# A change to a kernel

A Trainium2 kernel in raw Bass. Each change is traced through the code before it is run; then its result is given, and at the end why.

## The inputs

From the reference program:

~~~python
D_MODEL = 1024
BATCH = 1
SEQ = 512
DEPTH = 1
DEC_BATCH = 8
DEC_SEQ = 8
PAST_LEN = 4096
PAGE_SIZE = 128
PLE_DIM = 256
MIX_WIDTH = D_MODEL
MLSTM_WIDTH = MIX_WIDTH // 2
MLSTM_HEADS = 4
MLSTM_DH = MLSTM_WIDTH // MLSTM_HEADS
MLSTM_CHUNK = 64
POOL_WIDTH = MIX_WIDTH - MLSTM_WIDTH
POOL_WINDOWS = (2, 4, 8, 16)
POOL_GROUPS = len(POOL_WINDOWS)
POOL_GDIM = POOL_WIDTH // POOL_GROUPS
POOL_BUF = max(POOL_WINDOWS) - 1
IN_COLS = 4 * MLSTM_WIDTH + 2 * MLSTM_HEADS + POOL_WIDTH
N_EXPERTS = 64
TOP_K = 8
N_EXPERT_GROUPS = 8
TOPK_GROUPS = 4
EXPERT_FF = 256
SHARED_FF = 256
ROUTED_SCALE = 2.5
MOE_BLOCK = 1024
NORM_EPS = 1e-6
kernel_name = "hymba_mlstm_pool_moe_ple_step"
~~~

The reference program's inputs, by name, type and shape:

~~~text
x_prompt: float32 [1, 512, 1024]
x_sample: float32 [8, 8, 1024]
p_prompt: float32 [1, 1, 512, 256]
p_sample: float32 [1, 8, 8, 256]
state_C: float32 [1, 8, 4, 128, 128]
state_n: float32 [1, 8, 4, 128]
state_m: float32 [1, 8, 4]
state_pool: float32 [1, 8, 15, 512]
norm_mix_g: float32 [1, 1024]
w_in: float32 [1, 1024, 2568]
b_igate: float32 [1, 4]
b_fgate: float32 [1, 4]
head_norm_g: float32 [1, 512]
w_pool: float32 [1, 4, 128, 128]
pool_scale: float32 [1, 512]
w_out: float32 [1, 1024, 1024]
norm_ffn_g: float32 [1, 1024]
router_w: float32 [1, 1024, 64]
router_bias: float32 [1, 64]
ex_w1: float32 [1, 64, 1024, 256]
ex_w3: float32 [1, 64, 1024, 256]
ex_w2: float32 [1, 64, 256, 1024]
sh_w1: float32 [1, 1024, 256]
sh_w3: float32 [1, 1024, 256]
sh_w2: float32 [1, 256, 1024]
norm_ple_g: float32 [1, 1024]
w_ple_gate: float32 [1, 1024, 1024]
w_ple_proj: float32 [1, 256, 1024]
final_norm_g: float32 [1024]
~~~

## The kernel

This version passes the check below. Parts that the changes do not touch are left out, as marked.

~~~python
from contextlib import ExitStack
import concourse.bass as bass
from concourse import mybir
F32 = mybir.dt.float32
I32 = mybir.dt.int32
BF16 = mybir.dt.bfloat16
ALU = mybir.AluOpType
ACT = mybir.ActivationFunctionType
AX = mybir.AxisListType
P = 128
EPS = 1e-6
NEG = -1e30
# ... lines 13 to 15 left out
def psum_groups(NT, H, KH):
# ... lines 17 to 29 left out
    for h in range(H):
        g += [(("S", h, j), "v") for j in range(4)]
# ... lines 32 to 52 left out
    g += [(("shT", 1), "s"), (("ord",), "v"), (("sh", 2), "s"), (("pk", 0), "v"), (("shT", 4), "s")]
    g += [(("pT", i), "s") for i in range(NT)]
    g += [(("pk", 1), "v"), (("sh", 3), "s"), (("shT", 2), "s"), (("pk", 2), "v"), (("shT", 3), "s")]
# ... lines 56 to 67 left out
def expert_steps(kinds):
    steps, p = [], 0
    for kind in kinds:
        if kind == "S":
            steps.append(("S", (p,), 0))
            p += 1
        elif kind == "Q":
            steps.append(("Q", (p, p + 1), 0))
# ... lines 76 to 80 left out
def decoder_step(nc, x_prompt, x_sample, p_prompt, p_sample, state_C, state_n, state_m, state_pool,
# ... lines 82 to 86 left out
    _, SEQ, DM = x_prompt.shape
    NB, DS, _ = x_sample.shape
    H = state_C.shape[2]
    NE = ex_w1.shape[1]
    FF = ex_w1.shape[3]
    PLE = p_prompt.shape[3]
    R = state_pool.shape[2]
    NP_ = SEQ // P
    NT = NP_ + 1
# ... lines 96 to 120 left out
    for n, (_, places, _) in enumerate(HALF):
        for p in places:
# ... lines 123 to 125 left out
    for p in range(5, HP + 5):
        was = holds[HOMES[p % HP]]
        REFILL[ENDS[was]].append(p)
        holds[HOMES[p % HP]] = p if p < HP else p - HP
    assert sorted(ENDS) == list(range(HP)) and sum(map(len, REFILL.values())) == HP
    LANES = {"S": 4, "P": 3, "Q": 2}
# ... lines 132 to 135 left out
    TE = NE + 7
    assert (SEQ, NS, DM, H, NE, FF, PLE, R) == (512, 64, 1024, 4, 64, 256, 256, 15)
    STORES = 1 + 1 + NB + 2 + 1 + NB + 2
    BLK = [0]
    for j in range(NP_):
        BLK.append(BLK[-1] + SEQ - P * j)
    ctx = ExitStack()
    with ctx:
        def sb(name, shape, dt=F32):
            return ctx.enter_context(nc.sbuf_tensor(name, shape, dt))
        def sem(name):
            return ctx.enter_context(nc.semaphore(name))
# ... lines 148 to 152 left out
        y_dram = nc.dram_tensor("y_dram", [K * T + 2, DM], F32).ap()
# ... lines 154 to 158 left out
        ring = sb("ring", [P, 2, KT * 512])
# ... lines 160 to 165 left out
        before = sb("before", [P, P], BF16)
        onesb = sb("onesb", [P, P], BF16)
        onesf = sb("onesf", [P, P])
        iotaf = sb("iotaf", [P, P])
        iotaq = sb("iotaq", [P, 4])
        iotam, iotar = sb("iotam", [P, 3]), sb("iotar", [P, 2])
        pairs = sb("pairs", [P, NS])
        order = sb("order", [1, NE + 8], I32)
# ... lines 174 to 193 left out
        def carve(phase, n, at=None):
            if at is None:
                at = used[phase]
                used[phase] += n
                assert used[phase] <= ARENA
            return arena[:, at:at + n], at
        def mx(n):
            return carve("mixer", n)[0]
        def ex(n):
            return carve("experts", n)[0]
        def over(at, n):
            return carve("mixer", n, at)[0]
# ... lines 206 to 234 left out
        a_row, M_row, m_row = (mx(T)[0:H, :] for _ in range(3))
# ... lines 236 to 262 left out
        homes = [ex(WORDS + 2 * DM) for _ in range(2)]
# ... lines 264 to 268 left out
        NC = 5 * NT
        xgT_raw, xgT_at = carve("experts", 2 * DM)
        xgT = [xgT_raw[:, DM * k:DM * k + DM].rearrange("p (c t) -> p c t", t=P) for k in range(2)]
        np_w = ex(NE)[0:1, :]
        ex(2 * K * DM - TE * NC - used["experts"])
        table = ex(TE * NC).rearrange("p (e c) -> p e c", c=NC)
        tmod = table[:, :, 0:NT]
        tquo = table[:, :, NT:2 * NT]
        tpick = table[:, :, 2 * NT:NC].bitcast(BF16).rearrange("p e (i c) -> p e i c", c=6)
        xg = [ex(DM) for _ in range(2)]
        lower = ex(NG * NG).rearrange("p (a b) -> p a b", b=NG)
        top = ex(NT * K).rearrange("p (i k) -> p i k", k=K)
        ids, key_col, rank_col = (ex(1)[0:NE, :] for _ in range(3))
        revs = ex(NE)[0:NE, :]
        sh_at = anat_at - 2 * KT * FF
        assert used["experts"] <= sh_at and sh_at >= nb_at + H * DE
        og = [arena[:, sh_at + DM * k:sh_at + DM * k + DM] for k in range(2)]
        sw13 = arena[:, sh_at:anat_at].rearrange("p (w c f) -> p w c f", w=2, f=FF)
        ex(anat_at - used["experts"])
        hs = ex(FF)
        hh = ex(FF)
        hu = ex(FF)
        hT = ex(2 * P).rearrange("p (c t) -> p c t", t=P)
        cols = [ex(NC) for _ in range(2)]
        match32 = [ex(NT * P // 2).bitcast(BF16).rearrange("p (i q j) -> p i q j", q=4, j=32) for _ in range(2)]
        inq = [ex(NT * 4).rearrange("p (i a) -> p i a", a=4) for _ in range(2)]
        valq = [ex(NT * 4 * 6 // 2).bitcast(BF16).rearrange("p (i a c) -> p i a c", a=4, c=6) for _ in range(2)]
        picked = ex(4 * 6).rearrange("p (a c) -> p a c", c=6)
# ... lines 297 to 305 stand in the diff
        selb = ex(NT * NE // 2).bitcast(BF16).rearrange("p (i e) -> p i e", e=NE)
        sc_, bi_, t1_ = (g_a[:, NT * NE * k:NT * NE * (k + 1)].rearrange("p (i e) -> p i e", e=NE) for k in range(3))
        rbias = g_a[:, 3 * NT * NE:3 * NT * NE + NE]
        sw2 = arena[:, sh_at + 2 * DM:sh_at + 4 * DM].rearrange("p (c n) -> p c n", n=DM)
        ptile = mixpj[:, 0:NT * PLE].rearrange("p (i n) -> p i n", n=PLE)
        sel_at = DM // 2
        t2_, sel_, gt_ = (xgT_raw[:, sel_at + NT * NE * k:sel_at + NT * NE * (k + 1)].rearrange("p (i e) -> p i e", e=NE)
                          for k in range(3))
        gs_ = xgT_raw[:, sel_at + 3 * NT * NE:sel_at + 3 * NT * NE + 8 * NT * NG].rearrange(
            "p (k i g) -> p k i g", i=NT, g=NG)
        assert sel_at + 3 * NT * NE + 8 * NT * NG <= 2 * DM and KT * (T + NE) <= NT * DM
        assert xgT_at + sel_at >= v_at and xgT_at + 2 * DM <= nb_at and NT * PLE <= WORDS
        hTs = [mixpj[:, WORDS + 2 * P * i:WORDS + 2 * P * (i + 1)] for i in range(3)] + [
            xT_flat[:, WORDS:WORDS + 2 * P], mixpj[:, WORDS + 6 * P:WORDS + 6 * P + 2 * NS]]
        hTs = [t.rearrange("p (c t) -> p c t", c=2) for t in hTs]
        rw = mixpj[:, KT * T:KT * T + KT * NE].rearrange("p (c e) -> p c e", e=NE)
        QS = NB * (NS + DS)
        qws = [xT_flat[:, QS * h:QS * h + QS] for h in range(H)]
        qwd = xT_flat[:, 0:H * QS].rearrange("p (h b s) -> p h b s", h=H, s=NS + DS)[:, :, :, 0:DS]
        w_pj = arena[:, sh_at + 2 * DM:sh_at + 4 * DM].rearrange("p (c h n) -> p c h n", c=2, h=2)
        pTp = g_a[:, 0:2 * SEQ].rearrange("p (c t) -> p c t", t=SEQ)
        pTs = pTs_raw[:, :].rearrange("p (c t) -> p c t", t=NS)
        def pT(i):
            return pTp[:, :, P * i:P * i + P] if i < NP_ else pTs
        place32 = [c[:, 0:NT] for c in cols]
        placeq = [c[:, NT:2 * NT] for c in cols]
        pick6 = [c[:, 2 * NT:NC].bitcast(BF16).rearrange("p (i c) -> p i c", i=NT) for c in cols]
# ... lines 333 to 346 left out
        bank = [ctx.enter_context(nc.psum_tensor(f"bank{k}", [P, 512], F32)) for k in range(8)]
# ... lines 348 to 355 left out
        filled = sem("filled")
# ... lines 357 to 381 left out
        s_colx, s_inqx = sem("s_colx"), sem("s_inqx")
        s_gather = [sem("s_gather0"), sem("s_gather1")]
        s_scatter = [sem("s_scatter0"), sem("s_scatter1")]
        (s_cols, s_inq, s_onehot, s_index, s_picked, s_gate, s_h, s_xgT, s_out1, s_silu, s_hT, s_out0,
         s_psel, s_mm1, s_pht, s_mm2) = (sem(n) for n in (
             "s_cols", "s_inq", "s_onehot", "s_index", "s_picked", "s_gate", "s_h", "s_xgT", "s_out1", "s_silu",
             "s_hT", "s_out0", "s_psel", "s_mm1", "s_pht", "s_mm2"))
# ... lines 389 to 396 left out
        AT = {key: n for n, (key, _) in enumerate(GROUPS)}
# ... lines 398 to 401 left out
        def free_bank(pe, *key):
# ... lines 403 to 406 left out
            return bank[g % 8]
        def full_bank(eng, *key):
            eng.wait_ge(filled, AT[key] + 1)
            return bank[AT[key] % 8]
        def after(eng, *key):
            eng.wait_ge(filled, AT[key] + 1)
        def wait_drained(eng, *key):
            e, n = ORD[key]
            eng.wait_ge(drained[e], n)
        progress = {"v": 0, "s": 0}
        def drain(e, ins, *key):
            progress[e] += 1
            assert ORD[key] == (e, progress[e]), (key, ORD[key], progress[e])
            ins.then_inc(drained[e], 1)
        CH = ["q", "k", "u", "v", "o", "wo0", "wo1", "gt0", "gt1"]
        wcol0 = {"q": 0, "k": MW, "v": 2 * MW, "o": 3 * MW, "u": 4 * MW + 2 * H}
        LAST = {"q": ("q", 3, 1), "k": ("k", 3, 1), "u": ("u", 3, 1), "v": ("v", 4), "o": ("o", 3),
                "wo0": ("wo", 4, 0), "wo1": ("wo", 4, 0)}
        def chunk(name):
            return ring[:, CH.index(name) % 2, :]
        def chunk_in(eng, name):
            c = CH.index(name)
            eng.wait_ge(s_ring[c % 2], 16 * (c // 2 + 1))
        def kind(j):
            return HALF[j % HS][0]
        def shares(j):
            return kind(j) != "S"
        def places(j):
# ... lines 435 to 440 stand in the diff
            return HOMES[p % HP]
        def loads_before(p):
            q = p % HP
            return p // HP * LOADS[home(p)] + HOMES[0:q].count(home(p))
# ... lines 445 to 451 stand in the diff
        @block.sync
        def _(sp):
            xin = [x_prompt[0, P * i:P * i + P, :] for i in range(NP_)] + [x_sample.rearrange("b t d -> (b t) d")]
            sp.dma_start(x[:, 0, :], xin[0]).then_inc(s_x[0], 16)
            sp.dma_start(g1_row[:, :], norm_mix_g[0].rearrange("(c p) -> c p", p=P)).then_inc(s_ga, 16)
            for i in range(1, NT):
                sp.dma_start(x[0:ROWS[i], i, :], xin[i]).then_inc(s_x[i], 16)
            wi = w_in[0].rearrange("(c p) n -> p c n", p=P)
            sp.wait_ge(s_const, 1)
            sp.dma_start(wg[:, :, 0:H], wi[:, :, 4 * MW:4 * MW + H]).then_inc(s_wg, 16)
            sp.dma_start(wg[:, :, 32:32 + H], wi[:, :, 4 * MW + H:4 * MW + 2 * H]).then_inc(s_wg, 16)
            def load_chunk(name):
                c = CH.index(name)
                if c >= 2:
                    after(sp, *LAST[CH[c - 2]])
                if name in wcol0:
                    n0 = wcol0[name]
                    dst, src = chunk(name).rearrange("p (c n) -> p c n", n=512), wi[:, :, n0:n0 + 512]
                elif name[:2] == "wo":
                    n0 = 512 * int(name[2])
                    dst = chunk(name).rearrange("p (c n) -> p c n", n=512)
                    src = w_out[0].rearrange("(c p) n -> p c n", p=P)[:, :, n0:n0 + 512]
                else:
                    n0 = 512 * int(name[2])
                    dst = chunk(name).rearrange("p (c n) -> p c n", n=512)
# ... lines 477 to 547 left out
            def load13(k, e):
                for w, src in enumerate((ex_w1, ex_w3)):
                    sp.dma_start(w13[k][:, w],
                                 src[0, bass.ds(e, 1)].rearrange("a (p c) f -> p (a c) f", c=KT)).then_inc(s_w13[k], 16)
            def load2(k, e):
                sp.dma_start(w2s[k], ex_w2[0, bass.ds(e, 1)].rearrange("a (p c) n -> p (a c) n", c=2)
                             ).then_inc(s_w2[k], 16)
            def expert(m):
                return sp.value_load(order[0:1, bass.ds(m, 1)], min_val=0, max_val=NE - 1)
# ... lines 557 to 574 left out
            e, f = expert(3), expert(4)
# ... lines 576 to 584 left out
            def half_pass(done, place, stop):
                e = {}
                for n in range(HS + 1):
                    now = [p for p in REFILL[n] if p < stop] if n < HS else []
                    then = [p for p in REFILL[n - 1] if p < stop] if n else []
                    for p in now:
                        e[p] = expert(place(p))
                    if now:
                        sp.wait_ge(s_mm1, done + (n + 1))
                    for p in now:
                        load13(HOMES[p % HP], e[p])
                    if then:
                        sp.wait_ge(s_mm2, done + n)
# ... lines 598 to 639 left out
        def _(pool):
# ... lines 641 to 708 left out
            pool.tensor_copy(iotaf[:, :], iotai)
            for c in range(4):
                pool.memset(iotaq[:, c:c + 1], float(c))
            for c in range(3):
                pool.memset(iotam[:, c:c + 1], float(c))
            for c in range(2):
                pool.memset(iotar[:, c:c + 1], float(c))
# ... lines 716 to 733 left out
            for g in range(H):
# ... lines 735 to 739 left out
                at = 0
                for k in range(g + 1):
                    w = 1 << k
                    dst = wsum[:, k % 2, :]
                    at += w
                    ins = pool.tensor_tensor(dst[:, at:EXT], src[:, at:EXT], src[:, at - w:EXT - w], ALU.add)
# ... lines 746 to 760 left out
            pool.tensor_tensor(Ds, Ds, bd.unsqueeze(1).to_broadcast([NS, H, NS]), ALU.mult).then_inc(s_msks, 1)
            def root(n, r, i0, i1):
                pool.wait_ge(s_var, n + 1)
                nh = neg_half[0:r, :].unsqueeze(2).to_broadcast([r, i1 - i0, H])
# ... lines 765 to 791 left out
            for what, ps, _ in HALF:
                if what != "P":
                    for p in ps:
                        pool.memset(np_w[:, p:NE:HP], 4.0 / LANES[what])
            pool.tensor_copy(tpick[:, :, :, 0], partf[:, :].unsqueeze(1).to_broadcast([P, TE, NT]))
            pool.tensor_copy(tpick[:, :, :, 1], tilef[:, :].unsqueeze(1).to_broadcast([P, TE, NT]))
            pool.memset(xg[0], 0.0)
            link(pool.memset(xg[1], 0.0))
            RANKS = {"S": FIXED - 1, "P": FIXED + 1, "Q": NE - HP // 16 * 6}
            in_half = {"S": 2, "P": 24, "Q": 6}
            count = {"S": 0, "P": 0, "Q": 0}
            ranks = rank_i.rearrange("p (h q) -> p h q", h=2)
            for what, ps, n in HALF:
                if n == 0:
                    run = 4 if what == "P" else len(ps)
                    at = min(ps)
                    ins = pool.iota(ranks[:, :, at:at + run], pattern=[[in_half[what], 2], [1, run]],
# ... lines 809 to 816 left out
            pool.tensor_copy(rank_row, rank_i)
# ... lines 818 to 835 left out
            def gather(at, j):
                b, k = j % 2, depth(j)
                pool.wait_ge(s_index, at)
                wait_on_its_own()
                for a in range(4):
                    pool.indirect_dma_start(xg[b][:, 256 * a:256 * a + 256], None, xs_quarter,
                                            bass.IndirectOffsetOnAxis(slot[k][:, a:a + 1], 0),
# ... lines 843 to 848 left out
            with pool.Fori(0, passes, 1) as r:
                def scatter(base, j):
# ... lines 851 to 854 left out
                    pool.indirect_dma_start(y_dram, bass.IndirectOffsetOnAxis(outrow[b][:, 0:1], 0),
# ... lines 856 to 879 left out
        def _(act):
# ... lines 881 to 1018 left out
            with act.Fori(0, passes, 1) as r:
                def out(base, half, j):
# ... lines 1021 to 1023 left out
                    act.copy(og[b][:, 0:512], bank[5][:, :]).then_inc(s_out0, 1)
                def step(base, half, j, first=False):
                    act.wait_ge(s_mm1, base + (j + 1))
                    act.activation(hs, bank[2][:, 0:FF], ACT.Silu).then_inc(s_silu, 1)
# ... lines 1028 to 1030 left out
                    act.copy(hT, bank[4][:, 0:2 * P].rearrange("p (c t) -> p c t", t=P)).then_inc(s_hT, 1)
# ... lines 1032 to 1094 left out
        def _(dve):
# ... lines 1096 to 1121 left out
            for i in range(NT):
                r = ROWS[i]
                for n in range(2):
                    b = full_bank(dve, "x1T", i, n)
                    drain("v", dve.tensor_tensor(
                        xT[:, 4 * n:4 * n + 4, tok(i)], b[:, :].rearrange("p (c t) -> p c t", t=P)[:, :, 0:r],
                        g1[:, 4 * n:4 * n + 4].unsqueeze(2).to_broadcast([P, 4, r]), ALU.mult), "x1T", i, n)
# ... lines 1129 to 1153 left out
            m0b = m0row.unsqueeze(2).to_broadcast([H, NB, DS])
# ... lines 1155 to 1230 left out
            for h in range(H):
# ... lines 1232 to 1240 left out
                for j in range(NP_):
                    b = full_bank(dve, "S", h, j)
                    dve.wait_ge(s_msk, NP_ * h + j + 1)
                    drain("v", dve.tensor_tensor(PT[:, BLK[j]:BLK[j + 1]], b[:, 0:SEQ - P * j],
                                                 D[:, BLK[j]:BLK[j + 1]], ALU.mult), "S", h, j)
                wait_drained(dve, "S", h, NP_ - 1)
# ... lines 1247 to 1261 left out
            def weighted_k(h):
# ... lines 1263 to 1265 left out
                drain("v", dve.tensor_tensor(kw[:, h % 2], b[:, :].rearrange("p (j d) -> p j d", d=P),
                                             wcol[:, :, h:h + 1].to_broadcast([P, NP_, P]), ALU.mult), "kn", h)
            def state_v(h):
                if h:
                    after(dve, "C", h - 1, 2)
                dve.tensor_tensor(Vb[0:NS], v[0:NS, NP_, h, :].unsqueeze(1).to_broadcast([NS, NB, DE]),
                                  Ds[:, h, DS - 1:NS:DS].unsqueeze(2).to_broadcast([NS, NB, DE]), ALU.mult
# ... lines 1273 to 1282 left out
            def head_out(i):
# ... lines 1284 to 1288 left out
                link(dve.tensor_tensor(hb.rearrange("p (h d) -> p h d", d=P), (nb[:, i] if i < NP_ else nbs)[:, :, 0:P],
                                       fac[0:r, 5, i, :].unsqueeze(2).to_broadcast([r, H, P]), ALU.mult))
                dve.scalar_tensor_tensor(out=hb, in0=so[0:r, i, :], scalar=1.0, in1=hb, op0=ALU.add, op1=ALU.mult
                                         ).then_inc(s_ha, 1)
            def turn_ha(i):
                b = full_bank(dve, "haT", i)
                r = ROWS[i]
                drain("v", dve.tensor_tensor(
                    mixT[:, 0:H, tok(i)], b[:, :].rearrange("p (h t) -> p h t", t=P)[:, :, 0:r],
                    hn_g.unsqueeze(2).to_broadcast([P, H, r]), ALU.mult), "haT", i)
# ... lines 1299 to 1321 left out
            for k in range(2):
# ... lines 1323 to 1325 left out
                dve.tensor_tensor(Ds[:, hh2, :], ms[0:NS, :, 0:NS],
                                  anat[0:NS, 0, NP_, hh2].unsqueeze(2).to_broadcast([NS, 2, NS]), ALU.subtract)
# ... lines 1328 to 1394 left out
            def choose_groups(q):
                def spread(t):
                    return flat(t).unsqueeze(2).to_broadcast([P, q.n * NG, NG])
# ... lines 1398 to 1401 left out
                link(dve.tensor_tensor(q.bi, q.sc, rbias.unsqueeze(1).to_broadcast([P, q.n, NE]), ALU.add))
                link(dve.tensor_reduce(flat(q.g[0]), by_group(q.bi), AX.X, ALU.max))
                link(dve.tensor_tensor(by_group(q.t1), by_group(q.bi), spread(q.g[0]), ALU.is_equal))
# ... lines 1405 to 1412 left out
                for i in range(q.n):
                    s = q.g[3][:, i, :]
                    row_a = s.unsqueeze(2).to_broadcast([P, NG, NG])
                    row_b = s.unsqueeze(1).to_broadcast([P, NG, NG])
                    dve.tensor_tensor(q.t1[:, i, :].rearrange("p (a b) -> p a b", b=NG), row_b, row_a, ALU.is_gt)
                    dve.tensor_tensor(q.t2[:, i, :].rearrange("p (a b) -> p a b", b=NG), row_b, row_a, ALU.is_equal)
                link(dve.memset(small[0:1, 30:31], 0.0))
                low = lower.rearrange("p a b -> p (a b)").unsqueeze(1).to_broadcast([P, q.n, NE])
# ... lines 1421 to 1440 left out
            def weigh(q):
                link(dve.tensor_reduce(q.g[7][:, :, 0], q.gt, AX.X, ALU.add))
                link(dve.reciprocal(q.g[7][:, :, 1], q.g[7][:, :, 0]))
                link(dve.tensor_tensor(q.gt, q.gt, q.g[7][:, :, 1:2].to_broadcast([P, q.n, NE]), ALU.mult))
# ... lines 1445 to 1462 left out
            choose_groups(late)
            choose_experts(late)
            weigh(late)
            dve.wait_ge(s_const, 5)
            b = full_bank(dve, "pos")
            count = b[0:NE, NT * NE:(NT + 1) * NE]
            link(dve.scalar_tensor_tensor(out=keys, in0=count, scalar=float(NE), in1=revs, op0=ALU.mult, op1=ALU.add))
            link(dve.tensor_tensor(hits, keys, ident[0:NE, 0:NE], ALU.mult))
            link(dve.tensor_reduce(key_col, hits, AX.X, ALU.add))
            link(dve.tensor_scalar(hits, keys, key_col, None, ALU.is_gt))
            link(dve.tensor_reduce(rank_col, hits, AX.X, ALU.add))
            dve.tensor_scalar(hits, rank_row, rank_col, None, ALU.is_equal).then_inc(s_order, 1)
            pos = b[:, 0:NT * NE].rearrange("p (i e) -> p i e", e=NE)
            dve.scalar_tensor_tensor(out=t1_, in0=pos, scalar=1.0, in1=sel_, op0=ALU.add, op1=ALU.mult)
            drain("v", dve.tensor_reduce(np_f[0:1, 0:1], b[0:1, NT * NE:(NT + 1) * NE], AX.X, ALU.max), "pos")
            wait_drained(dve, "pos")
            place_i, quo_i = sc_.bitcast(I32), bi_.bitcast(I32)
            link(dve.tensor_scalar(place_i, t1_, -1.0, None, ALU.add))
            link(dve.tensor_single_scalar(quo_i, place_i, 5, ALU.arith_shift_right))
            link(dve.tensor_copy(tquo[:, 0:NE, :].rearrange("p e i -> p i e"), quo_i))
            link(dve.tensor_single_scalar(quo_i, place_i, 31, ALU.bitwise_and))
            link(dve.tensor_copy(tmod[:, 0:NE, :].rearrange("p e i -> p i e"), quo_i))
            b = full_bank(dve, "ord")
            dve.tensor_scalar(order[0:1, 0:NE], b[0:1, 0:NE], 0.25, None, ALU.add).then_inc(s_order, 1)
            drain("v", dve.tensor_scalar(np_k[:, :], b[0:1, NE:2 * NE], 0.25, None, ALU.add), "ord")
# ... lines 1488 to 1502 stand in the diff
                dve.tensor_tensor(match32[b].rearrange("p i q j -> p i (q j)"),
# ... lines 1504 to 1535 stand in the diff
                dve.wait_ge(s_token, at)
                dve.tensor_scalar(slot[k][:, :], token[k % 2][:, :], 0.5, quarter[:, 0:1], ALU.mult, ALU.add
                                  ).then_inc(s_index, 1)
                dve.wait_ge(s_picked, at)
                dve.tensor_reduce(rowf[k % 2][:, :], picked[:, :, 0:3], AX.XY, ALU.add).then_inc(s_gate, 1)
                done(dve.tensor_reduce(gate[k][:, :], picked[:, :, 3:6], AX.XY, ALU.add))
# ... lines 1542 to 1561 stand in the diff
            link(dve.tensor_reduce(np_f[0:1, 3:4], np_c[:, :], AX.X, ALU.max))
            link(dve.tensor_tensor(np_f[0:1, 0:1], np_f[0:1, 0:1], np_f[0:1, 3:4], ALU.max))
            link(dve.tensor_scalar(np_f[0:1, 1:2], np_f[0:1, 0:1], -0.5, 1.0 / P, ALU.add, ALU.mult))
            link(dve.tensor_scalar(np_c[:, 0:PASSES - 1], iotaf[0:1, 1:PASSES], np_f[0:1, 1:2], None, ALU.is_lt))
            link(dve.tensor_reduce(np_f[0:1, 2:3], np_c[:, 0:PASSES - 1], AX.X, ALU.add))
            dve.tensor_copy(np_i[0:1, 1:2], np_f[0:1, 2:3])
            dve.tensor_scalar(np_i[0:1, 0:1], np_f[0:1, 2:3], 1.0, None, ALU.add).then_inc(s_np, 1)
            dve.wait_ge(s_silu_sh, NT)
            after(dve, "shT", 2)
# ... lines 1571 to 1577 stand in the diff
                row = table[:, bass.ds(heads[k], 1), :]
                dve.tensor_copy(table[:, NE + k:NE + k + 1, 0:NT], row[:, :, 0:NT])
                dve.tensor_scalar(table[:, NE + k:NE + k + 1, NT:2 * NT], row[:, :, NT:2 * NT],
                                  (-4.0, -3.0, -3.0, -3.0, -3.0, -3.0)[k], None, ALU.add)
                dve.tensor_copy(table[:, NE + k:NE + k + 1, 2 * NT:NC], row[:, :, 2 * NT:NC])
            dve.wait_ge(s_np, 1)
            passes = dve.value_load(np_i[0:1, 0:1], min_val=1, max_val=PASSES)
            with dve.Fori(0, passes, 1) as r:
                def out(base, half, j):
                    b = (j + 1) % 2
                    dve.wait_ge(s_mm2, base + j)
                    dve.wait_ge(s_scatter[b], half + (j + 1) // 2 * 16)
                    dve.tensor_copy(outrow[b][:, :], yrow[depth(j - 1)][:, :])
                    dve.tensor_copy(og[b][:, 512:DM], bank[6][:, :]).then_inc(s_out1, 1)
                def add_second(ys, n):
                    dve.wait_ge(s_yf, ys + (n + 1))
                    b = bank[Y_BANKS[n % 3]]
                    if n == 0:
                        parts = [(x[0:NS, NP_, 0:512], b[0:NS, :]), (x[0:NS, NP_, 512:DM], b[NS:2 * NS, :])]
                    else:
                        c = 512 * ((n - 1) % 2)
                        parts = [(x[:, (n - 1) // 2, c:c + 512], b[:, :])]
                    for into, y in parts:
                        ins = dve.scalar_tensor_tensor(out=into, in0=y, scalar=in_first[0:y.shape[0], :], in1=into,
                                                       op0=ALU.mult, op1=ALU.add)
                    ins.then_inc(s_yd, 1)
                def step(base, half, rows, mixed, ys, j, first=False):
                    dve.wait_ge(s_silu, base + (j + 1))
                    dve.scalar_tensor_tensor(out=hh, in0=bank[2][:, FF:2 * FF], scalar=gate[depth(j)][:, 0:1],
                                             in1=hs, op0=ALU.mult, op1=ALU.mult).then_inc(s_h, 1)
                    if not first:
                        out(base, half, j)
# ... lines 1610 to 1622 stand in the diff
                dve.wait_ge(s_onehot, r * STEPS + (STEPS + 4))
                dve.tensor_scalar(iotaq[:, :], iotaq[:, :], 4.0, None, ALU.add).then_inc(s_place, 1)
                dve.tensor_scalar(iotam[:, :], iotam[:, :], 3.0, None, ALU.add).then_inc(s_place, 1)
                dve.tensor_scalar(iotar[:, :], iotar[:, :], 2.0, None, ALU.add).then_inc(s_place, 1)
                dve.wait_ge(s_yd, r * NY + NY)
                dve.memset(in_first, 0.0).then_inc(s_place, 1)
                dve.wait_ge(s_place, r * 4 + 4)
            dve.wait_ge(s_gather[0], passes * (STEPS * 32) + 64)
            dve.wait_ge(s_gather[1], passes * (STEPS * 32) + 64)
            dve.wait_ge(s_xgT, passes * STEPS + 2)
            def add_up(a):
                i = TAIL[a]
                r = ROWS[i]
                if i == NP_:
                    b = full_bank(dve, "ysum")
                    dve.tensor_tensor(x[0:r, i, 0:512], b[0:r, :], x[0:r, i, 0:512], ALU.add)
                    drain("v", dve.tensor_tensor(x[0:r, i, 512:DM], b[r:2 * r, :], x[0:r, i, 512:DM], ALU.add),
                          "ysum")
                    wait_drained(dve, "ysum")
                    dve.sem_inc(s_xsum, 1)
                    return
                y = y8[a % 2][0:r]
                for q in range(1, 4):
                    for p in range(2 if q == 1 else 1):
                        dve.wait_ge(s_y8[a % 2][q - p], 16 * ((a + 1) // 2))
                    link(dve.tensor_tensor(y[:, 0:2], y[:, 0:2], y[:, 2 * q:2 * q + 2], ALU.add))
                link(dve.tensor_tensor(x[0:r, i, :], y[:, 0], x[0:r, i, :], ALU.add))
                dve.tensor_tensor(x[0:r, i, :], y[:, 1], x[0:r, i, :], ALU.add).then_inc(s_xsum, 1)
            def x3t(a):
# ... lines 1652 to 1654 left out
                drain("v", dve.tensor_tensor(
                    xT[:, 0:4, tok(i)], b[:, :].rearrange("p (c t) -> p c t", t=P)[:, :, 0:r],
                    g3[:, 0:4].unsqueeze(2).to_broadcast([P, 4, r]), ALU.mult), "x3T", i, 0)
# ... lines 1658 to 1707 left out
        def _(pe):
# ... lines 1709 to 1801 left out
            for h in range(H):
                for j in range(NP_):
                    b = free_bank(pe, "S", h, j)
# ... lines 1805 to 1809 left out
                wait_drained(pe, "S", h, NP_ - 1)
                for i in range(NP_):
                    b = free_bank(pe, "num", h, i)
                    for j in range(i + 1):
                        at = BLK[j] + P * (i - j)
                        ins = pe.matmul(b[:, 0:DE], PT[:, at:at + P], v[:, j, h, :], start=(j == 0), stop=(j == i))
# ... lines 1816 to 1882 left out
            def turn_h(i):
                r = ROWS[i]
                pe.wait_ge(s_hsh, SHARED_ORDER.index(i) + 1)
# ... lines 1886 to 1953 left out
            pe.transpose(b[0:NB * H, 0:P], C0[:, :, :, P].rearrange("p b h -> p (b h)"), ident[:, :])
            pe.transpose(b[0:H, P:2 * P], Cp[:, :, P], ident[:, :]).then_inc(filled, 1)
            pe.wait_ge(s_sh, 16 * 8)
            first(0, 0, 3)
            router(3)
            first(0, 3, 5)
            turn_x(4)
            first(0, 5, KT)
            router(4)
            first(1)
            turn_h(0)
            first(NP_)
            def positions():
                pe.wait_ge(s_sel0, 2)
                b = free_bank(pe, "pos")
                for i in range(NT + 1):
                    for k in range(min(i + 1, NT)):
                        ins = pe.matmul(b[:, NE * i:NE * i + NE], before[:, :] if k == i else onesb[:, :],
                                        selb[:, k, :], start=(k == 0), stop=(k == min(i, NT - 1)))
                ins.then_inc(filled, 1)
            positions()
            turn_h(1)
            first(2, 0, 4)
            pe.wait_ge(s_order, 1)
            b = free_bank(pe, "ord")
# ... lines 1979 to 2007 stand in the diff
            for i in range(NT):
                r = ROWS[i]
                b = free_bank(pe, "pT", i)
                for c in range(2):
                    ins = pe.transpose(b[:, P * c:P * c + r], ptile[0:r, i, P * c:P * c + P], ident[0:r, 0:r])
                ins.then_inc(filled, 1)
            first(3, 0, 2)
            first_pick(1)
            first(3, 2, KT)
            turn_h(2)
            first_pick(2)
            turn_h(3)
            pe.wait_ge(s_np, 1)
            passes = pe.value_load(np_i[0:1, 0:1], min_val=1, max_val=PASSES)
            for key, _ in GROUPS[AT["shT", 3] - 7:AT["shT", 3] + 1]:
                wait_drained(pe, *key)
            with pe.Fori(0, passes, 1) as r:
                def lanes(j):
                    n = P * LANES[kind(j)] // 4
                    return (slice(0, n), slice(n, P)) if shares(j) else (slice(0, P),)
                def in_lanes(b, j, lhs, rhs, start, stop):
                    if kind(j) != "P":
                        for t, p in zip(lanes(j), places(j)):
                            ins = pe.matmul(b[t, :], lhs[:, t], rhs(home(p)), start=start, stop=stop)
                        return ins
                    own, common = places(j)
                    for lane in range(4):
                        t = slice(LANE * lane, LANE * lane + LANE)
                        ins = pe.matmul(b[t, :], lhs[:, t], rhs(home(own if lane < 3 else common)), start=start,
                                        stop=stop)
                    return ins
                def mm2(base, r, j):
                    pe.wait_ge(s_hT, base + (j + 1))
                    for p in places(j):
                        pe.wait_ge(s_w2[home(p)], r * (LOADS[home(p)] * 32) + (loads_before(p) * 16 + 16))
                    for half in range(2):
                        n = slice(512 * half, 512 * half + 512)
                        for c in range(2):
                            ins = in_lanes(bank[5 + half], j, hT[:, c], lambda k: w2s[k][:, c, n], c == 0, c == 1)
                    ins.then_inc(s_mm2, 1)
                def second(ys, n):
                    if n >= 3:
                        pe.wait_ge(s_yd, ys + (n - 2))
                    else:
                        pe.wait_ge(s_sh2, 16)
                    b = bank[Y_BANKS[n % 3]]
                    if n == 0:
                        h = hTs[NP_]
                        two_lanes(b, lambda c: h[:, c], lambda c: sw2[:, c, 0:512], lambda c: sw2[:, c, 512:DM], 512, 2
                                  ).then_inc(s_yf, 1)
                        return
                    h, at = hTs[(n - 1) // 2], 512 * ((n - 1) % 2)
                    reduce_over(b[:, :], lambda c: h[:, c], lambda c: sw2[:, c, at:at + 512], 2).then_inc(s_yf, 1)
                def step(base, r, j):
                    b = j % 2
                    for n in SECOND.get(j, ()):
                        second(r * NY, n)
                    for p in places(j):
                        pe.wait_ge(s_w13[home(p)], r * (LOADS[home(p)] * 64) + (loads_before(p) * 32 + 32))
                    pe.wait_ge(s_xgT, base + (j + 1))
                    for c in range(KT):
                        wc = 2 * (c % 4) + c // 4
# ... lines 2070 to 2079 stand in the diff
                    for c in range(2):
                        ins = pe.transpose(bank[4][:, P * c:P * c + P], hh[:, c:FF:2], ident[:, :])
                    ins.then_inc(s_pht, 1)
                for j in range(STEPS):
                    step(r * STEPS, r, j)
                pe.wait_ge(s_out1, r * STEPS + (STEPS - 1))
                mm2(r * STEPS, r, STEPS - 1)
            def pj(i):
                r = ROWS[i]
                w = w_pj
                if i == NP_:
                    b = free_bank(pe, "pj", i, 0)
                    two_lanes(b, lambda c: pT(i)[:, c], lambda c: w[:, c, 0], lambda c: w[:, c, 1], 512, 2
                              ).then_inc(filled, 1)
                    return
                for n in range(2):
                    pj_half(i, n)
            def pj_half(i, n):
                b = free_bank(pe, "pj", i, n)
                leave_loop(AT["pj", i, n] % 8)
                reduce_over(b[:, :], lambda c: pT(i)[:, c], lambda c: w_pj[:, c, n], 2).then_inc(filled, 1)
            def leave_loop(k):
                if k == 5:
                    pe.wait_ge(s_out0, passes * STEPS)
                if k == 6:
# ... lines 2105 to 2116 left out
            def gate_part(i, n, c0, c1):
                r = ROWS[i]
                w = chunk(f"gt{n}").rearrange("p (c n) -> p c n", n=512)
                for c in range(c0, c1):
                    ins = pe.matmul(bank[AT["gt", i, n] % 8][0:r, :], xT[:, c, tok(i)], w[:, c, :], start=(c == 0),
# ... lines 2122 to 2168 left out
def kernel(**inputs):
# ... lines 2170 to 2175 left out
    for name in _INS:
        a = _np.ascontiguousarray(inputs[name])
        arrays[f"in_{name}"] = a
        args.append(nc.dram_tensor(f"in_{name}", a.shape, _mybir.dt.from_np(a.dtype), kind="ExternalInput").ap())
    depth, batch = inputs["p_prompt"].shape[:2]
    heads, dh = inputs["state_n"].shape[2:]
# ... lines 2182 to 2184 left out
    for b in (batch, nb):
        shapes += [(depth, b, heads, dh, dh), (depth, b, heads, dh), (depth, b, heads), (depth, b, rows, width)]
    for name, shape in zip(_OUTS, shapes):
        args.append(nc.dram_tensor(f"out_{name}", shape, _mybir.dt.float32, kind="ExternalOutput").ap())
# ... lines 2189 to 2191 left out
~~~

## The check

Each version is built for the chip and then run in the instruction-level simulator with its race detector on. The run must end, and the outputs must be finite and agree with the reference within bounds. A version can fail by a data race, a semaphore race, a deadlock, NaN or inf, wrong values, a read of memory that it has not written, or a refusal by the build. The simulator fills memory that was never written with NaN and refuses most reads of bytes that still belong to an earlier tile. The race detector takes semaphore waits and drains, with what follows from them, as order. Queue order serves between TensorE's matmuls and transposes, except in the row-tile case below; on another engine it does not order a compute instruction's write after an earlier compute instruction's read, whatever the distance. It also counts as data races, when nothing orders them, two engines on one PSUM bank and 32-partition quadrant, reads included; two matmuls from different row tiles of one tiling mode into one bank and quadrant; and two Pool instructions in which different Q7 cores both read or both write the same 16 partitions, the cores being counted from each operand's start partition. A wait on an engine's compute instruction covers its earlier compute instructions. Most reads of SBUF or PSUM bytes last written under another tensor's name are refused, padding included.

## Change 1, to the kernel above

~~~diff
--- before.py
+++ after.py
@@ -297,9 +297,11 @@
         colsx = ex(NC)
         matchx_raw = ex(NT * P // 2)
         matchx = matchx_raw.bitcast(BF16).rearrange("p (i q j) -> p i q j", q=4, j=32)
-        inqx = ex(NT * 2).rearrange("p (i a) -> p i a", a=2)
-        valqx = ex(NT * 2 * 6 // 2).bitcast(BF16).rearrange("p (i a c) -> p i a c", a=2, c=6)
-        rank_row, keys, hits = (ex(NE)[0:NE, :] for _ in range(3))
+        rank_row, keys = (ex(NE)[0:NE, :] for _ in range(2))
+        hits_raw = ex(NE)
+        hits = hits_raw[0:NE, :]
+        inqx = hits_raw[:, 0:NT * 3].rearrange("p (i a) -> p i a", a=3)
+        valqx = hits_raw[:, NT * 3:NT * 3 + NT * 3 * 6 // 2].bitcast(BF16).rearrange("p (i a c) -> p i a c", a=3, c=6)
         np_k, np_c = keys[0:1, :].bitcast(I32), rank_row[0:1, :]
         rank_i, rev_i = (matchx_raw[0:NE, NE * k:NE * k + NE].bitcast(I32) for k in range(2))
         id_i = matchx_raw[0:NE, 2 * NE:2 * NE + 1].bitcast(I32)
@@ -435,6 +437,8 @@
             return [HP * (j // HS) + p for p in HALF[j % HS][1]]
         def turn_of(j):
             return HALF[j % HS][2]
+        def joins(j):
+            return kind(j) == "Q" or (kind(j) == "P" and turn_of(j) == 0)
         def depth(j):
             return j % STEPS % DEPTH
         def home(p):
@@ -445,7 +449,7 @@
         Y_BANKS = (0, 1, 3)
         SHARED = [0]
         for j in range(2 * STEPS):
-            SHARED.append(SHARED[-1] + shares(j))
+            SHARED.append(SHARED[-1] + joins(j))
         def bc(dram_row, n=P):
             return dram_row.partition_broadcast(n)
         block = ctx.enter_context(nc.Block())
@@ -1488,15 +1492,9 @@
             dve.wait_ge(s_split, 2)
             def expert(m):
                 return dve.value_load(order[0:1, bass.ds(m, 1)], min_val=0, max_val=NE + AHEAD - 1)
-            def one_hot_shared(at, n, b, e0, e1, j):
-                w = LANES[kind(j)]
-                wx = 4 - w
-                lanes = iotam[:, :] if w == 3 else iotar[:, :]
-                lanes_x = iotam[:, turn_of(j):turn_of(j) + 1] if w == 3 else iotar[:, :]
-                dve.tensor_copy(cols[b], table[:, bass.ds(e0, 1), :].rearrange("p a c -> p (a c)")
+            def one_hot(at, b, e, w, lanes):
+                dve.tensor_copy(cols[b], table[:, bass.ds(e, 1), :].rearrange("p a c -> p (a c)")
                                 ).then_inc(s_cols, 1)
-                dve.tensor_copy(colsx, table[:, bass.ds(e1, 1), :].rearrange("p a c -> p (a c)")
-                                ).then_inc(s_colx, 1)
                 dve.wait_ge(s_cols, at)
                 dve.tensor_tensor(inq[b][:, :, 0:w], placeq[b].unsqueeze(2).to_broadcast([P, NT, w]),
                                   lanes.unsqueeze(1).to_broadcast([P, NT, w]), ALU.is_equal).then_inc(s_inq, 1)
@@ -1504,32 +1502,29 @@
                                   place32[b].unsqueeze(2).to_broadcast([P, NT, P]),
                                   iotaf[:, :].unsqueeze(1).to_broadcast([P, NT, P]), ALU.is_equal)
                 dve.wait_ge(s_inq, at)
-                dve.tensor_tensor(valq[b][:, :, 0:w], inq[b][:, :, 0:w].unsqueeze(3).to_broadcast([P, NT, w, 6]),
-                                  pick6[b].unsqueeze(2).to_broadcast([P, NT, w, 6]), ALU.mult)
+                return dve.tensor_tensor(valq[b][:, :, 0:w], inq[b][:, :, 0:w].unsqueeze(3).to_broadcast([P, NT, w, 6]),
+                                         pick6[b].unsqueeze(2).to_broadcast([P, NT, w, 6]), ALU.mult)
+            def one_hot_common(n, e, w, lanes):
+                dve.tensor_copy(colsx, table[:, bass.ds(e, 1), :].rearrange("p a c -> p (a c)")
+                                ).then_inc(s_colx, 1)
                 dve.wait_ge(s_colx, n)
-                dve.tensor_tensor(inqx[:, :, 0:wx], colsx[:, NT:2 * NT].unsqueeze(2).to_broadcast([P, NT, wx]),
-                                  lanes_x.unsqueeze(1).to_broadcast([P, NT, wx]), ALU.is_equal).then_inc(s_inqx, 1)
+                dve.tensor_tensor(inqx[:, :, 0:w], colsx[:, NT:2 * NT].unsqueeze(2).to_broadcast([P, NT, w]),
+                                  lanes.unsqueeze(1).to_broadcast([P, NT, w]), ALU.is_equal).then_inc(s_inqx, 1)
                 dve.tensor_tensor(matchx.rearrange("p i q j -> p i (q j)"),
                                   colsx[:, 0:NT].unsqueeze(2).to_broadcast([P, NT, P]),
                                   iotaf[:, :].unsqueeze(1).to_broadcast([P, NT, P]), ALU.is_equal)
                 dve.wait_ge(s_inqx, n)
-                dve.tensor_tensor(valqx[:, :, 0:wx], inqx[:, :, 0:wx].unsqueeze(3).to_broadcast([P, NT, wx, 6]),
+                dve.tensor_tensor(valqx[:, :, 0:w], inqx[:, :, 0:w].unsqueeze(3).to_broadcast([P, NT, w, 6]),
                                   colsx[:, 2 * NT:NC].bitcast(BF16).rearrange("p (i c) -> p i c", i=NT).unsqueeze(2)
-                                  .to_broadcast([P, NT, wx, 6]), ALU.mult).then_inc(s_onehot, 1)
-            def one_hot(at, b, e):
-                dve.tensor_copy(cols[b], table[:, bass.ds(e, 1), :].rearrange("p a c -> p (a c)")
-                                ).then_inc(s_cols, 1)
-                dve.wait_ge(s_cols, at)
-                dve.tensor_tensor(inq[b], placeq[b].unsqueeze(2).to_broadcast([P, NT, 4]),
-                                  iotaq[:, :].unsqueeze(1).to_broadcast([P, NT, 4]), ALU.is_equal).then_inc(s_inq, 1)
-                dve.tensor_tensor(match32[b].rearrange("p i q j -> p i (q j)"),
-                                  place32[b].unsqueeze(2).to_broadcast([P, NT, P]),
-                                  iotaf[:, :].unsqueeze(1).to_broadcast([P, NT, P]), ALU.is_equal)
-                dve.wait_ge(s_inq, at)
-                dve.tensor_tensor(valq[b], inq[b].unsqueeze(3).to_broadcast([P, NT, 4, 6]),
-                                  pick6[b].unsqueeze(2).to_broadcast([P, NT, 4, 6]), ALU.mult).then_inc(s_onehot, 1)
-            def index(at, k, b, done):
-                got = b[:, 0:24].rearrange("p (a c) -> p a c", c=6)
+                                  .to_broadcast([P, NT, w, 6]), ALU.mult)
+            def one_hots(base, mixed, j, own, common):
+                if joins(j):
+                    w, lanes = (3, iotam[:, :]) if kind(j) == "P" else (2, iotar[:, :])
+                    one_hot_common(mixed + SHARED[j + 1], common, w, lanes)
+                w, lanes = {"S": (4, iotaq[:, :]), "P": (3, iotam[:, :]), "Q": (2, iotar[:, :])}[kind(j)]
+                one_hot(base + (j + 1), j % 2, own, w, lanes).then_inc(s_onehot, 1)
+            def index(at, k, b, t, done):
+                got = b[:, 6 * t:6 * t + 24].rearrange("p (a c) -> p a c", c=6)
                 dve.tensor_reduce(token[k % 2][:, :], got[:, :, 0:2], AX.X, ALU.add).then_inc(s_token, 1)
                 dve.tensor_tensor(picked, got, diagq[:, :].unsqueeze(2).to_broadcast([P, 4, 6]), ALU.mult
                                   ).then_inc(s_picked, 1)
@@ -1542,20 +1537,20 @@
                 dve.wait_ge(s_gate, at)
                 dve.tensor_scalar(yrow[k][:, :], rowf[k % 2][:, :], 8.0 * FAR, None, ALU.add)
             def first_index(j):
-                index(j + 1, j, full_bank(dve, "pk", j), lambda ins: drain("v", ins, "pk", j))
+                index(j + 1, j, full_bank(dve, "pk", j), turn_of(j), lambda ins: drain("v", ins, "pk", j))
             def turned_rows(at, b):
                 dve.wait_ge(s_gather[b], at)
                 dve.transpose(xgT[b][:, :, :].rearrange("p c (a t) -> p a c t", t=32),
                               xg[b].rearrange("p (a c t) -> p a c t", c=KT, t=32)).then_inc(s_xgT, 1)
             heads = [NE - 1 - k for k in range(FIXED)]
-            one_hot(1, 0, heads[0])
+            one_hots(0, 0, 0, heads[0], None)
             first_index(0)
-            one_hot_shared(2, SHARED[2], 1, heads[1], heads[2], 1)
+            one_hots(0, 0, 1, heads[1], heads[2])
             wait_drained(dve, "ord")
             dve.wait_ge(s_order, 2)
             heads += [expert(k) for k in range(FIXED, AHEAD - 1)]
             first_index(1)
-            one_hot_shared(3, SHARED[3], 0, heads[3], heads[2], 2)
+            one_hots(0, 0, 2, heads[3], None)
             link(dve.tensor_scalar(np_k[:, :], np_k[:, :], 6, 1023, ALU.arith_shift_right, ALU.bitwise_and))
             link(dve.tensor_copy(np_c[:, :], np_k[:, :]))
             link(dve.tensor_tensor(np_c[:, :], np_c[:, :], np_w[:, :], ALU.mult))
@@ -1571,7 +1566,7 @@
             dve.tensor_tensor(hh, hu, hs, ALU.mult).then_inc(s_hsh, 1)
             first_index(2)
             turned_rows(64, 0)
-            one_hot_shared(4, SHARED[4], 1, heads[4], heads[2], 3)
+            one_hots(0, 0, 3, heads[4], None)
             turned_rows(64, 1)
             heads += [expert(AHEAD - 1)]
             for k in range(AHEAD):
@@ -1610,13 +1605,10 @@
                     for n in SECOND.get(j, ()):
                         add_second(ys, n)
                     dve.wait_ge(s_psel, base + (j + 1))
-                    index(base + (j + 4), depth(j + 3), bank[7], lambda ins: None)
+                    index(base + (j + 4), depth(j + 3), bank[7], turn_of(j + 3), lambda ins: None)
                     turned_rows(rows + (j // 2 + 2) * 64, j % 2)
-                    e = [expert(p) for p in places(j + 4)]
-                    if shares(j + 4):
-                        one_hot_shared(base + (j + 5), mixed + SHARED[j + 5], j % 2, e[0], e[1], j + 4)
-                    else:
-                        one_hot(base + (j + 5), j % 2, e[0])
+                    own, common = (places(j + 4) + [None])[0:2]
+                    one_hots(base, mixed, j + 4, expert(own), expert(common) if joins(j + 4) else None)
                 for j in range(STEPS):
                     step(r * STEPS, r * (STEPS * 8), r * (STEPS * 32), r * SHARED[STEPS], r * NY, j, j == 0)
                 out(r * STEPS, r * (STEPS * 8), STEPS)
@@ -1979,29 +1971,23 @@
             pe.matmul(b[0:1, 0:NE], ids, hits, start=True, stop=True)
             pe.matmul(b[0:1, NE:2 * NE], key_col, hits, start=True, stop=True).then_inc(filled, 1)
             first(2, 4, KT)
-            def pick(at, b, out):
+            def pick(at, b, out, j, common):
+                t, w = turn_of(j), LANES[kind(j)]
                 pe.wait_ge(s_onehot, at)
                 for i in range(NT):
-                    ins = pe.matmul(out[:, 0:24], match32[b][:, i].rearrange("p q j -> p (q j)"),
-                                    valq[b][:, i].rearrange("p a c -> p (a c)"), start=(i == 0), stop=(i == NT - 1))
-                return ins
-            def pick_shared(at, b, out, j):
-                w = LANES[kind(j)]
-                pe.wait_ge(s_onehot, at)
-                for i in range(NT):
-                    pe.matmul(out[:, 0:6 * w], match32[b][:, i].rearrange("p q j -> p (q j)"),
-                              valq[b][:, i, 0:w].rearrange("p a c -> p (a c)"), start=(i == 0), stop=(i == NT - 1))
-                for i in range(NT):
-                    ins = pe.matmul(out[:, 6 * w:24], matchx[:, i].rearrange("p q j -> p (q j)"),
-                                    valqx[:, i, 0:4 - w].rearrange("p a c -> p (a c)"), start=(i == 0),
+                    ins = pe.matmul(out[:, 6 * t:6 * t + 6 * w], match32[b][:, i].rearrange("p q j -> p (q j)"),
+                                    valq[b][:, i, 0:w].rearrange("p a c -> p (a c)"), start=(i == 0),
                                     stop=(i == NT - 1))
+                if common:
+                    wx = 3 if kind(j) == "P" else 2
+                    for i in range(NT):
+                        ins = pe.matmul(out[:, 6 * w:6 * w + 6 * wx], matchx[:, i].rearrange("p q j -> p (q j)"),
+                                        valqx[:, i, 0:wx].rearrange("p a c -> p (a c)"), start=(i == 0),
+                                        stop=(i == NT - 1))
                 return ins
             def first_pick(j):
                 b = free_bank(pe, "pk", j)
-                if shares(j):
-                    pick_shared(j + 1, j % 2, b, j).then_inc(filled, 1)
-                else:
-                    pick(j + 1, j % 2, b).then_inc(filled, 1)
+                pick(j + 1, j % 2, b, j, j > 0).then_inc(filled, 1)
             first_pick(0)
             turn_h(NP_)
             pe.wait_ge(s_p, 16 * NT)
@@ -2070,10 +2056,7 @@
                         ins = in_lanes(bank[2], j, xgT[b][:, c], lambda k: w13[k][:, :, wc, :], c == 0, c == KT - 1)
                     ins.then_inc(s_mm1, 1)
                     pe.wait_ge(s_gate, base + (j + 3))
-                    if shares(j + 3):
-                        pick_shared(base + (j + 4), (j + 3) % 2, bank[7], j + 3).then_inc(s_psel, 1)
-                    else:
-                        pick(base + (j + 4), (j + 3) % 2, bank[7]).then_inc(s_psel, 1)
+                    pick(base + (j + 4), (j + 3) % 2, bank[7], j + 3, joins(j + 3) or j == 0).then_inc(s_psel, 1)
                     if j:
                         mm2(base, r, j - 1)
                     pe.wait_ge(s_h, base + (j + 1))
~~~

### Trace

**Step 1. The hunks in order.**
- Carving: `inqx` and `valqx` lose their own space and move onto `hits_raw`, with width 3 instead of 2. `hits` becomes rows 0 to 63 of the same 64 words.
- `joins(j)` is new: Q, or P with turn 0. `SHARED` now counts joins.
- DVE one-hots: `one_hot_shared` splits into `one_hot` and `one_hot_common`, chosen by `one_hots`. Semaphores are `s_cols`, `s_inq`, `s_colx`, `s_inqx` and `s_onehot`.
- `index` reads 24 columns starting at `6 * t`, with t the turn.
- DVE prologue: one-hots for steps 0 to 3; only step 1 gets a common expert.
- DVE loop: index for j+3, one-hots for j+4.
- PE: `pick` and `pick_shared` merge. Own columns start at 6t; the common columns follow if `common`.
- PE loop: `common` is `joins(j + 3) or j == 0`, into bank 7.

**Step 2. Space.** `hits_raw = ex(NE)` is 64 words. `inqx` takes NT*3 = 15 words. `valqx` takes words 15 to 15+45 = 60. 60 is at most 64, and word 15 is 4-byte aligned, legal for bf16. The region shrinks by the removed 10+30 words, so nothing overflows.

**Step 3. Is `hits` still being read when `inqx` first lands on it?** Its last readers are the two "ord" matmuls, the second ending in `.then_inc(filled, 1)`. DVE executes `b = full_bank(dve, "ord")`, which waits `filled`, before `one_hots(0, 0, 1, ...)` writes `inqx`. A wait on an engine's compute instruction covers its earlier compute instructions, so both reads are covered. `rank_row` and `keys`, reused as `np_c` and `np_k`, do not lie in `hits_raw`.

**Step 4. Semaphore counts.** The prologue pairs heads[1] with heads[2] at step 1, as the old call did with heads[2] at steps 2 and 3 too. The old `lanes_x = iotam[:, turn_of(j):turn_of(j) + 1]` gives each P step one common lane by turn. So step 0 is S and steps 1, 2, 3 are the three turns of one P group; step 1 is turn 0, since it alone receives a common expert. `SHARED[2]` = 1, and `one_hot_common` waits `s_colx` and `s_inqx` for 1 after one increment each. At step 2 `joins` is false and no count moves. In the loop, `mixed + SHARED[j + 5]` adds one per joining step; each pass contributes `SHARED[STEPS]`. The counts agree.

**Step 5. Can DVE overwrite `matchx` or `valqx` while PE needs it?** The common one-hot of step 1 is used by picks 1, 2 and, through `j == 0`, 3. DVE in loop step 0 waits `s_psel` for base + 1, which is pick 3's completion, before `one_hots(..., 4, ...)`. That wait also orders `colsx` and `inqx` against the earlier reads reaching that pick through `s_onehot`. In `one_hots`, `s_onehot` now rides on the own `valq` write, issued after the common writes; the wait covers them. Ordered.

**Step 6. Column layout for a P group.** w = 3, wx = 3. Own columns are `6 * t : 6 * t + 18`. Common columns are `6 * w : 6 * w + 18`, that is 18 to 36. `index` reads 6t to 6t+24.
- t = 0: own 0 to 18, common 18 to 36, read 0 to 24: three own lanes and common lane 0.
- t = 1: own 6 to 24, read 6 to 30: the fourth lane should be common lane 1 at 24 to 30.
- t = 2: own 12 to 30, read 12 to 36: the fourth lane should be common lane 2 at 30 to 36.

The design lets own columns cover common lanes already consumed. With common left from the turn-0 pick in bank 7, a middle group works: pick 4 writes both, picks 5 and 6 write own only. The `start` matmul clears the bank's bits and not its data, as the Trainium skill's PSUM page states, so columns 24 to 36 survive. For Q, own is 0 to 12 and common 12 to 24, disjoint at turn 0.

**Step 7. What about picks 2 and 3, where `common` is true at turns 1 and 2?** The prologue puts picks 1 and 2 in separate "pk" groups, so `first_pick(j)` passes `j > 0`, repeating the common product. In `pick` the own loop runs first, and `if common:` runs second.
- Pick 2, t = 1: own fills 6 to 24. Then common with `start=(i == 0)` overwrites 18 to 36. Own lane 2, at 18 to 24, is replaced by common lane 0.
- Pick 3, t = 2, at loop j = 0: own fills 12 to 30. Common overwrites 18 to 36. Own lanes 1 and 2 are replaced by common lanes 0 and 1.

TensorE writes land in issue order by the Trainium skill's PSUM page, so the common data always win. Nothing after the common loop rewrites own columns before `index` reads. This happens on every schedule and again at j = 0 of each later pass.

**Step 8. What does that do to the data?** For step 3, `index` turns 12 to 36 into tokens, gates and output rows: own lane 0, then common lanes 0, 1 and 2. Matmuls in `in_lanes` still use the own expert for lanes 0 to 2. Tokens at positions 32 to 95 of heads[4] are not processed in this pass; later passes advance `iotam` by 3 lanes and never come back to them. Average load is 576*8/64 = 72 tokens per expert, so lanes beyond 32 are very probably occupied for an expert placed this early. For step 2, positions 64 to 95 of heads[3] are lost similarly. Common lanes 0 and 1 are scattered again with the wrong expert.

**Step 9. Finite or not?** The scatter writes individual rows of `y_dram`, shaped `[K * T + 2, DM]`, and `add_up` adds eight slots per token (`y8`). The lost (token, slot) rows receive no write from their own expert. `y_dram` is a fresh DRAM tensor, filled with NaN where unwritten, and no printed line clears it. The y8 load lines are left out. A lost row is then read as NaN by the `y8` load. If an unseen line zeroed `y_dram`, the result would be finite and wrong instead. The duplicated common rows come from consecutive scatters on different buffers; whether they count as unordered writes rests on lines left out.

**Step 10. Forecast.** Space, waits and counts hold. The certain fault is the order within `pick` at steps 2 and 3: the common product overwrites own lanes, so rows of `y_dram` stay unwritten. NaN is the likeliest first sign; wrong finite values come next, and a race on duplicated rows is less likely.

Verdict before the run: it produces NaN or inf (chance of passing: 4 in 100).

### Result

The version failed with a data race.

~~~text
RaceCondition: Single-core race (core 0)
WRITE(y_dram) without proper synchronization with prior op WRITE(y_dram) that updates s_scatter1 to 32, but this WRITE only waited on s_scatter1 >= 16. Both are SDMA packets (numbered per (queue, engine) ring, over the whole run, in the order their producers registered them): prior is packet #23 on SWDGE queue 0 (qPoolDynamic) engine 8; current is packet #28 on SWDGE queue 0 (qPoolDynamic) engine 8: same ring (engine 8), but no packet from #23 up to (not including) #28 carries DMB or WB, and a bit on the later packet itself orders nothing before it. Remedy: DMB or WB on the earlier packet (or  [cut]
Prior Instruction I-2082 :  PL DMACopy out=[dt.float32@y_dram_set:[[1024, 4610], [1, 1024]]] in=[dt.float32@arena_set+19682:[[25450, 128], [1, 1024]], dt.int32@outrow1_set:[[1, 128], [1, 1]], R[Pool_val_4607_2080]] queue=qPoolDynamic mode=Copy oob_is_err=False cce_op=AluOpType.bypass single_packet=False ant_dge_precooked=False  update:S[s_scatter1]+=16
Current Instruction I-2105 :  PL DMACopy out=[dt.float32@y_dram_set:[[1024, 4610], [1, 1024]]] in=[dt.float32@arena_set+18658:[[25450, 128], [1, 1024]], dt.int32@outrow0_set:[[1, 128], [1, 1]], R[Pool_val_4607_2103]] queue=qPoolDynamic mode=Copy oob_is_err=False cce_op=AluOpType.bypass single_packet=False ant_dge_precooked=False  update:S[s_scatter0]+=16
~~~

## Trying a fix

Step 7 found it. The cut message pairs I-2082 (`s_scatter1` to 32) with I-2105, which waited for 16: by `out`'s counts, steps 1 and 2, sharing common lane 0's `y_dram` rows. A common-first, own-last `pick` restores distinct rows, including at `j == 0`.

~~~diff
--- before.py
+++ after.py
@@ -1975,14 +1975,14 @@
                 t, w = turn_of(j), LANES[kind(j)]
                 pe.wait_ge(s_onehot, at)
+                if common:
+                    wx = 3 if kind(j) == "P" else 2
+                    for i in range(NT):
+                        pe.matmul(out[:, 6 * w:6 * w + 6 * wx], matchx[:, i].rearrange("p q j -> p (q j)"),
+                                  valqx[:, i, 0:wx].rearrange("p a c -> p (a c)"), start=(i == 0),
+                                  stop=(i == NT - 1))
                 for i in range(NT):
                     ins = pe.matmul(out[:, 6 * t:6 * t + 6 * w], match32[b][:, i].rearrange("p q j -> p (q j)"),
                                     valq[b][:, i, 0:w].rearrange("p a c -> p (a c)"), start=(i == 0),
                                     stop=(i == NT - 1))
-                if common:
-                    wx = 3 if kind(j) == "P" else 2
-                    for i in range(NT):
-                        ins = pe.matmul(out[:, 6 * w:6 * w + 6 * wx], matchx[:, i].rearrange("p q j -> p (q j)"),
-                                        valqx[:, i, 0:wx].rearrange("p a c -> p (a c)"), start=(i == 0),
-                                        stop=(i == NT - 1))
                 return ins
             def first_pick(j):
~~~

With own last, turn 1 reads own 6 to 24 and common lane 1 at 24 to 30; turn 2 reads own 12 to 30 and lane 2 at 30 to 36. The returned instruction is still the last one, so every semaphore count stays. The own `start` clears bits, not the finished common data. The remaining risk is a second fault in reusing `colsx` or the bank 7 lanes, resting on the left-out order of `HALF`; the printed waits look sufficient. Chance of passing: 88 in 100.

The patched version passed the check.

The pass confirms that `pick` with own last gives the steps distinct rows. It cures the fault and adds no wait; it gives up no part of the change, though at turns 1 and 2 the common product still fills lanes that own then overwrites. No other printed place needs mending. That the `HALF` order keeps bank 7's common lanes was left-out ground. The patched version was not run on a chip, and no hunk was tested alone.

## Why change 1 failed

The deciding rule is the Trainium skill's DMA page's: between two DMAs the kernel author has the completion semaphore, and a shared queue or engine is no substitute. Before the change, own ended at `6 * w` and common filled `6 * w:24`, so neither covered the other and consecutive steps named different rows. A chip is harmed (not run): by the code, own lanes are dropped and common rows recomputed with the own expert's weights.

The trace in hindsight. Step 7 reached the cause and its column numbers recount correctly. The ranking in step 10 failed. Step 9 said that whether duplicated rows count as unordered "rests on lines left out", and step 10 ranked the race behind NaN and wrong finite values. The waits of `scatter` itself are indeed not printed, but the printed `out` already points to no order: buffers alternate by `b = (j + 1) % 2`, and each waits only its own `s_scatter[b]`, so the design relies on consecutive steps naming different rows.

Order of events settled the rest. Step 2's scatter collides with step 1's inside the first pass, whereas a lost row could show only after the loop. The failing run stopped before that, so whether NaN would have followed was not tested. In the patched version own lanes are written last, so none is lost.

To carry over. When a change makes several steps draw lanes from one shared product, list the columns that each turn writes and reads, in the order of the writes; a lane delivered twice becomes two indirect scatters to one row, so check whether a semaphore orders those scatters before ranking later effects such as unwritten rows.
